# A change to a kernel

A Trainium2 kernel in raw Bass. Each change is traced through the code before it is run; then its result is given, and at the end why.

## The inputs

From the reference program:

~~~python
D_MODEL = 1024
BATCH = 1
SEQ = 256
DEPTH = 2
GRID_W = 64
N_FOURIER_GROUPS = 4
FOURIER_GROUP_DIM = D_MODEL // N_FOURIER_GROUPS
N_HEADS = 16
HEAD_DIM = D_MODEL // N_HEADS
WIN_H_MAX = 8
WIN_W = 16
D_FF_DENSE = 2816
N_EXPERTS = 8
TOP_K = 2
D_FF_EXPERT = 3584
MOE_BLOCK = 256
RMS_EPS = 1e-6
N_EVEN = (DEPTH + 1) // 2
N_ODD = DEPTH // 2
kernel_name = "hybrid_fnet_natten_moe_encoder"
_drawn_inputs = setup_inputs
def setup_inputs(seed: int = 0) -> dict:
    key = jax.random.key(seed)
    ks = jax.random.split(key, 20)
    def w(k, shape, fan_in):
        return jax.random.normal(k, shape, jnp.float32) * (fan_in ** -0.5)
    return {
        "x": jax.random.normal(ks[0], (BATCH, SEQ, D_MODEL), jnp.float32),
        "norm_mix": 1.0 + 0.02 * jax.random.normal(ks[1], (DEPTH, D_MODEL), jnp.float32),
        "norm_ffn": 1.0 + 0.02 * jax.random.normal(ks[2], (DEPTH, D_MODEL), jnp.float32),
        "fourier_w_in": w(ks[3], (N_EVEN, D_MODEL, D_MODEL), D_MODEL),
        "fourier_w_out": w(ks[4], (N_EVEN, D_MODEL, D_MODEL), D_MODEL),
        "nat_w_qkv": w(ks[5], (N_ODD, D_MODEL, 3 * D_MODEL), D_MODEL),
        "nat_rpb": 0.1 * jax.random.normal(ks[6], (N_ODD, N_HEADS, 2 * WIN_H_MAX - 1, 2 * WIN_W - 1), jnp.float32),
        "nat_w_o": w(ks[7], (N_ODD, D_MODEL, D_MODEL), D_MODEL),
        "ffn_w_gate": w(ks[8], (N_EVEN, D_MODEL, D_FF_DENSE), D_MODEL),
        "ffn_w_up": w(ks[9], (N_EVEN, D_MODEL, D_FF_DENSE), D_MODEL),
        "ffn_w_down": w(ks[10], (N_EVEN, D_FF_DENSE, D_MODEL), D_FF_DENSE),
        "router_w": w(ks[11], (N_ODD, D_MODEL, N_EXPERTS), D_MODEL),
        "router_b": 0.01 * jax.random.normal(ks[12], (N_ODD, N_EXPERTS), jnp.float32),
        "expert_w_gate": w(ks[13], (N_ODD, N_EXPERTS, D_MODEL, D_FF_EXPERT), D_MODEL),
        "expert_w_up": w(ks[14], (N_ODD, N_EXPERTS, D_MODEL, D_FF_EXPERT), D_MODEL),
        "expert_w_down": w(ks[15], (N_ODD, N_EXPERTS, D_FF_EXPERT, D_MODEL), D_FF_EXPERT),
        "final_norm": 1.0 + 0.02 * jax.random.normal(ks[16], (D_MODEL,), jnp.float32),
    }
def setup_inputs(seed=0):
    import zlib
    import numpy as np
    out = dict(_drawn_inputs(seed))
    spreads = {}
    factors = {'router_b': 4.34, 'final_norm': 2.865}
    for name, (base, spread) in spreads.items():
        noise = np.random.default_rng([zlib.crc32(name.encode()), seed]).standard_normal(out[name].shape)
        drawn = base * np.exp(spread * noise) if base else spread * noise
        out[name] = __import__('jax').numpy.asarray(drawn.astype(out[name].dtype))
    for name, factor in factors.items():
        out[name] = (out[name] * factor).astype(out[name].dtype)
    return out
~~~

## The kernel

This version passes the check below. Parts that the changes do not touch are left out, as marked.

~~~python
import concourse.bass as bass
from concourse import mybir
from contextlib import ExitStack
import numpy as np
P = 128
D = 1024
S = 256
NB = S // P
KD = D // P
GRID = 64
ROWS = S // GRID
WIN_W = 16
WIN_H_MAX = 8
HEADS = 16
# ... lines 15 to 18 left out
NE = 8
EPS = 1e-6
BANK = 512
PIECE = 2048
RAW = 7
SPLIT = 3
# ... lines 25 to 76 left out
    kind, c, half = EXPERT[j]
# ... lines 78 to 81 left out
def trunk(nc, x, norm_mix, norm_ffn, w_in, w_out, w_qkv, w_o, ffg, ffu, ffd, router_w, router_b,
          ewg, ewu, ewd, final_norm, gains_c, slide_c, dft_c, mask_c, ident_c, before_c, count_c, out):
    f32, f32r, bf16, i32 = mybir.dt.float32, mybir.dt.float32r, mybir.dt.bfloat16, mybir.dt.int32
    ALU, ACT, AX = mybir.AluOpType, mybir.ActivationFunctionType, mybir.AxisListType
    dense, at, widths = dense_pieces(w_in[0], w_out[0], ffg[0], ffu[0], ffd[0], w_qkv[0], w_o[0])
    N0 = len(dense)
    dense += [expert_source(ewg, ewu, ewd, 0, j) for j in range(SPLIT)]
# ... lines 89 to 91 left out
    raw = [sb(f"raw{i}", [P, PIECE]) for i in range(RAW)]
    w_hi = [sb(f"w_hi{i}", [P, PIECE], f32r) for i in range(SPLIT)]
    w_lo = [sb(f"w_lo{i}", [P, PIECE], f32r) for i in range(SPLIT)]
# ... lines 95 to 98 left out
    act_hi = sb("act_hi", [P, KD, S], f32r)
    act_lo = sb("act_lo", [P, KD, S], f32r)
# ... lines 101 to 103 left out
    half_power = sb("half_power", [P, NB])
    silu_g = [sb(f"silu_g{i}", [P, BANK]) for i in range(2)]
# ... lines 106 to 111 left out
    def layout(entries, off):
        made = {}
        for name, shape, dt in entries:
            made[name] = nc.alloc_sbuf_tensor_at(name, shape, dt, offset=off)
            off += width_of(shape)
        return made
    bias_l = [("bias", [P, HEADS * SHIFTS, GRID], f32)]
# ... lines 119 to 121 left out
    attn_l = bias_l + [("qT", [P, KD, S], f32), ("kT", [P, KD, S], f32),
                       ("v", [P, NB, D], f32), ("probT", [P, 2, NB * S], f32), ("neg_max", [P, 2, NB], f32),
                       ("p_sum", [P, NB, HEADS], f32), ("p_inv", [P, NB, HEADS], f32)]
    moe_l = [("gain", [P, 2, D], f32), ("hn_hi", [P, NB, D], f32r), ("hn_lo", [P, NB, D], f32r), ("xg_hi", [P, KD, P], f32r),
             ("xg_lo", [P, KD, P], f32r), ("y_hi", [P, D], f32r), ("y_lo", [P, D], f32r), ("xg", [P, D], f32), ("sel", [P, NB, P], f32r),
             ("selT", [P, NB, P], f32r), ("rw", [P, KD, NE], f32), ("rw_hi", [P, KD, NE], f32r),
             ("rw_lo", [P, KD, NE], f32r), ("rb", [P, NE], f32), ("count", [P, S], f32), ("before", [P, P], f32),
             ("ones", [P, P], bf16), ("before_h", [P, P], bf16), ("logitT", [P, S], f32), ("logit", [P, NB, NE], f32), ("top", [P, 2, NB], f32), ("eq", [P, NB, NE], f32),
             ("cand", [P, NB, NE], f32), ("idx", [P, 2, NB], f32), ("first", [P, NB, NE], f32),
             ("second", [P, NB, NE], f32), ("rest", [P, NB, NE], f32), ("used", [P, NB, NE], bf16),
             ("gap", [P, NB], f32), ("ratio", [P, NB], f32), ("den", [P, NB], f32), ("g1", [P, NB], f32),
             ("g2", [P, NB], f32), ("weight", [P, NB, NE], f32), ("slot", [P, NB, 2 * NE], f32),
             ("most", [P, 1], f32), ("flag", [P, 1], i32)]
# ... lines 135 to 137 left out
    fo, mo = (layout(l, arena_start) for l in (fourier_l, moe_l))
    behind_bias = arena_start + width_of(bias_l[0][1])
    att = layout(attn_l, arena_start)
    bias_raw = layout([("bias_raw", [P, HEADS * SHIFTS, GRID], f32)], behind_bias)["bias_raw"]
    fo |= layout([("dft_raw", [P, NB, 3 * S], f32)], arena_start + sum(width_of(shape) for _, shape, _ in fourier_l[:-1]))
    bank = {n: nc.alloc_psum_tensor(f"bank_{n}", [P, BANK], f32) for n in ("G0", "G1", "U0", "U1", "Y0", "Y1", "T0", "T1")}
    G, U, Y, T = ([bank[f"{n}0"], bank[f"{n}1"]] for n in "GUYT")
    TY = [T[0], T[1], Y[0], Y[1]]
    OTS = [G[0], G[1], U[0], Y[0]]
    def two(bk):
        return bk[:].rearrange("p (k s) -> p k s", k=2)
    def four(bk):
        return bk[:].rearrange("p (k s) -> p k s", k=4)
    def sem(name):
        return nc.alloc_semaphore(name)
    raw_in = [sem(f"raw_in{i}") for i in range(RAW)]
    hi_made, lo_made, piece_used = sem("hi_made"), sem("lo_made"), sem("piece_used")
    s_const, s_dft, s_mask, s_rout, s_gain, s_out = (sem(f"s_{n}") for n in ("const", "dft", "mask", "rout", "gain", "out"))
    s_bias = [sem(f"s_bias{step}") for step in range(BIAS_STEPS)]
    s_x = [sem(f"s_x{c}") for c in range(2)]
    h_half, sq_done, rstd_chain, rstd_done, hn_scaled, hn_done = (sem(n) for n in (
        "h_half", "sq_done", "rstd_chain", "rstd_done", "hn_scaled", "hn_done"))
    tr_done, act_hi_done, act_lo_done = sem("tr_done"), sem("act_hi_done"), sem("act_lo_done")
    dft_hi_done, dft_lo_done, u_psum, u_hi_done, u_lo_done = (sem(n) for n in ("dft_hi_done", "dft_lo_done", "u_psum", "u_hi_done", "u_lo_done"))
    pt_psum, pt_hi_done, pt_lo_done, ft_psum, ft_hi_done, ft_lo_done, fo_psum = (sem(n) for n in (
        "pt_psum", "pt_hi_done", "pt_lo_done", "ft_psum", "ft_hi_done", "ft_lo_done", "fo_psum"))
    d_gate, d_silu, d_up, d_hid, d_hidT, d_hidT_hi, d_hidT_lo, d_down, d_added = (sem("d_" + n) for n in (
        "gate", "silu", "up", "hid", "hidT", "hidT_hi", "hidT_lo", "down", "added"))
    qkv_psum, qkv_act, qkv_dve, qkT_psum, qT_act, qT_dve = (sem(n) for n in (
        "qkv_psum", "qkv_act", "qkv_dve", "qkT_psum", "qT_act", "qT_dve"))
    bias_done, a_score, a_biased, a_max, a_exp, a_inv, a_pT, a_pTcopy, a_pv, a_out, a_oT, a_ohi, a_olo, ao_psum = (sem(n) for n in (
        "bias_done", "a_score", "a_biased", "a_max", "a_exp", "a_inv", "a_pT", "a_pTcopy", "a_pv", "a_out", "a_oT", "a_ohi", "a_olo", "ao_psum"))
    logitT_done, before_done, hnr_hi, hnr_lo, rw_hi_done, rw_lo_done, ones_done, logit_psum, gap_done, ratio_done, used_done, rank_psum, flag_done, dve_chain = (sem(n) for n in (
        "logitT_done", "before_done", "hnr_hi", "hnr_lo", "rw_hi_done", "rw_lo_done", "ones_done", "logit_psum", "gap_done", "ratio_done", "used_done", "rank_psum", "flag_done", "dve_chain"))
    e_xg_act, e_xg_dve, e_xT, e_silu, e_hid, e_hidT, e_hidT_hi, e_hidT_lo, e_selT, e_selT_copy, e_sel, e_gather, e_xhi, e_xlo, e_yhi, e_ylo, e_scatter, e_added = (
        sem("e_" + n) for n in ("xg_act", "xg_dve", "xT", "silu", "hid", "hidT", "hidT_hi", "hidT_lo", "selT", "selT_copy",
                                "sel", "gather", "xhi", "xlo", "yhi", "ylo", "scatter", "added"))
    e_y, moe_done, fin_gain, fin_act, fin_dve = (sem(n) for n in ("e_y", "moe_done", "fin_gain", "fin_act", "fin_dve"))
    W0 = at["wo"][0][0]
    DC = len(widths)
    EXPERTS = {0: (0, NE), 1: (NE, 2 * NE)}
    def piece(j, E, back=0):
        return j + 1 - back if E is None else E * PER_EXPERT + (N0 + j + 1 - back)
    def slot_of(j, E, n):
        return (j if E is None else N0 + j) % n
# ... lines 183 to 188 stand in the diff
    OT = [U[0], Y[0], G[0], G[1]]
    WO = [[U[0], Y[0]], T]
    def HT(c):
        return G if c == DC - 1 else T
    def projected(eng, first_block, c, pieces, b):
        if b < NB - 1:
            eng.wait_ge(first_block, c + 1)
        else:
            eng.wait_ge(piece_used, pieces[-1] + 1)
# ... lines 198 to 200 left out
    def _(sp):
        def load(j, E, src, tiles):
            s = slot_of(j, E, RAW)
            if has_before(j, E, RAW):
                sp.wait_ge(lo_made, piece(j, E, RAW))
            sp.dma_start(raw[s][:].rearrange("p (k n) -> p k n", k=tiles), src).then_inc(raw_in[s], 16)
        for c in range(2):
            cs = slice(BANK * c, BANK * (c + 1))
            sp.dma_start(h[:, :, cs], x[0, :, cs].rearrange("(b p) d -> p b d", p=P)).then_inc(s_x[c], 16)
        for j, (src, tiles, _) in enumerate(dense):
# ... lines 211 to 213 left out
        def expert_loads(E):
            for j in range(SPLIT, PER_EXPERT + SPLIT):
                e = E % NE if j < PER_EXPERT else (E + 1) % NE
# ... lines 217 to 220 left out
        sp.wait_ge(flag_done, 1)
        over = sp.value_load(mo["flag"][0:1, 0:1], min_val=0, max_val=1)
# ... lines 223 to 230 left out
    def _(pool):
        def rstds(i):
            pool.wait_ge(sq_done, NB * (i + 1))
            nc.gpsimd.tensor_scalar(rstd[:, i], sumsq[:, i], 1.0 / D, EPS, ALU.mult, ALU.add).then_inc(rstd_chain, 1)
            pool.wait_ge(rstd_chain, i + 2)
            nc.gpsimd.tensor_tensor(rstd[:, i], rstd[:, i], half_power[:], ALU.pow).then_inc(rstd_done, 1)
        nc.gpsimd.memset(half_power[:], -0.5).then_inc(rstd_chain, 1)
        for i in range(3):
            rstds(i)
        pool.wait_ge(a_pv, HEADS)
        for n, g in enumerate((norm_ffn[1:2, :], final_norm.rearrange("(a n) -> a n", a=1))):
# ... lines 242 to 246 left out
        nc.gpsimd.memset(mo["ones"][:], 1.0).then_inc(ones_done, 1)
        nc.gpsimd.memset(mo["slot"][:], -1.0).then_inc(ones_done, 1)
        pool.wait_ge(s_gain, 32)
        for c in range(2):
            pool.wait_ge(h_half, 4 + c + 1)
            cs = slice(BANK * c, BANK * (c + 1))
            nc.gpsimd.tensor_tensor(hn[:, :, cs], h[:, :, cs], mo["gain"][:, 0:1, cs].to_broadcast([P, NB, BANK]),
# ... lines 254 to 257 left out
    def _(act):
        made = [0]
        def split_hi(j, E):
            s, w = slot_of(j, E, RAW), slot_of(j, E, SPLIT)
            rounds = 16 * (j // RAW + 1) if E is None else 16 * ((N0 + j) // RAW + 1) + E * (16 * PER_EXPERT // RAW)
            act.wait_ge(raw_in[s], rounds)
# ... lines 264 to 269 stand in the diff
                made[0] += 1
        whole = [(s_x[1], 16), (h_half, 2), (h_half, 4), (h_half, 6), (moe_done, 1)]
        def squares(i):
            act.wait_ge(*whole[i])
            if i == 0:
                act.wait_ge(s_x[0], 16)
            for b in range(NB):
                terms = mo["hn_hi"] if i >= 3 else hn
                nc.scalar.activation(terms[:, b], h[:, b], ACT.Square, accum_out=sumsq[:, i, b:b + 1]).then_inc(sq_done, 1)
        def stream_hi(i, half):
            for q in (2 * half, 2 * half + 1):
                act.wait_ge(tr_done, 4 * i + q + 1)
                for k in range(2):
                    last = nc.scalar.activation(act_hi[:, 2 * q + k], two(STREAM[i][q])[:, k], ACT.Copy,
                                                scale=gains[:, i, 2 * q + k:2 * q + k + 1])
                last.then_inc(act_hi_done, 1)
# ... lines 286 to 291 stand in the diff
        split_past(0)
        squares(0)
        act.wait_ge(rstd_done, 1)
        for c in range(2):
            split_past(at["w_in"][c][-1])
            for b in range(NB):
                projected(act, u_psum, c, at["w_in"][c], b)
                nc.scalar.activation(fo["u_hi"][:, b, BANK * c:BANK * (c + 1)], (G, U)[c][b][:], ACT.Copy,
                                     scale=rstd[:, 0, b:b + 1]).then_inc(u_hi_done, 1)
            if c == 0:
                act.wait_ge(s_dft, 16)
                nc.scalar.activation(fo["dft_hi"][:], fo["dft_raw"][:], ACT.Copy).then_inc(dft_hi_done, 1)
        for g in range(KD // 2 + 1):
            for m in (2 * g, 2 * g + 1) if g < KD // 2 else ():
# ... lines 306 to 308 left out
                nc.scalar.activation(fo["pt_hi"][:, m % PT], T[m % 2][:], ACT.Copy).then_inc(pt_hi_done, 1)
            for m in (2 * g - 2, 2 * g - 1) if g else ():
                act.wait_ge(ft_psum, m + 1)
                nc.scalar.activation(act_hi[:, m], Y[m % 2][:, :S], ACT.Copy).then_inc(ft_hi_done, 1)
        split_past(at["w_out"][0][-1] + 1)
        stream_hi(1, 0)
        split_past(at["w_out"][1][-1])
        stream_hi(1, 1)
        split_past(at["w_out"][1][-1] + 1)
        squares(1)
        def load_bias(step):
            half, rows = step // 2, HEADS * SHIFTS // 2
# ... lines 321 to 324 left out
        def dense_hidden_hi(c, blocks=range(NB)):
            for b in blocks:
# ... lines 327 to 329 left out
                nc.scalar.activation(hidT_hi[b][:, :widths[c]], HT(c)[b][:, :widths[c]], ACT.Copy).then_inc(d_hidT_hi, 1)
        act.wait_ge(rstd_done, 2)
        for c in range(DC):
            w = widths[c]
            split_past(at["gate"][c][-1])
            for b in range(NB):
# ... lines 336 to 338 left out
                nc.scalar.activation(silu_g[b][:, :w], G[b][:, :w], ACT.Silu, scale=rstd[:, 1, b:b + 1]).then_inc(d_silu, 1)
            if c:
                dense_hidden_hi(c - 1)
            split_past(at["up"][c][-1])
            if c < BIAS_STEPS:
                load_bias(c)
            if 0 < c < DC - 1:
                split_past(at["down"][c - 1][-1])
        n = at["down"][-1][-1]
        split_past(n - 2)
        dense_hidden_hi(DC - 1, [0])
        split_past(n - 1)
        dense_hidden_hi(DC - 1, [1])
        split_past(n)
        stream_hi(2, 0)
        stream_hi(2, 1)
        split_past(at["down"][-1][-1] + 1)
# ... lines 356 to 365 stand in the diff
            if 2 <= c < 4:
                act.wait_ge(qkT_psum, 2 * (c - 1))
            dst = QK[c % 2][0][:] if c < 4 else att["v"][:, 0, BANK * (c - 4):BANK * (c - 3)]
            nc.scalar.activation(dst, (G, U)[c % 2][0][:], ACT.Copy, scale=rstd[:, 2, 0:1]).then_inc(qkv_act, 1)
            if 1 <= c < 5:
                act.wait_ge(qkT_psum, 2 * c - 1)
                dst = att["qT"] if c < 3 else att["kT"]
                m = 4 * ((c - 1) % 2)
                nc.scalar.activation(dst[:, m:m + 2], two((T, Y)[(c - 1) % 2][0]), ACT.Copy).then_inc(qT_act, 1)
        split_past(W0 - 2)
        for i in range(HEADS + 2):
# ... lines 377 to 387 stand in the diff
                    act.wait_ge(a_pT, i - 1)
                for b in range(NB):
                    last = nc.scalar.activation(hid[i % 2][:, S * b:S * (b + 1)], silu_g[i % 2][:, S * b:S * (b + 1)],
                                                ACT.Exp, bias=att["neg_max"][:, i % 2, b:b + 1],
                                                accum_out=att["p_sum"][:, NB - 1 - b, i:i + 1])
                    last.then_inc(a_exp, 1)
            if 2 <= i < HEADS + 2:
                g = i - 2
                act.wait_ge(a_pT, g + 1)
# ... lines 397 to 404 stand in the diff
        stream_hi(3, 0)
        stream_hi(3, 1)
        squares(3)
        act.wait_ge(rstd_done, 4)
# ... lines 409 to 415 stand in the diff
            act.wait_ge(e_gather, 2 * E1 - 1)
            nc.scalar.activation(mo["xg"][:, :BANK], G[1][:], ACT.Copy).then_inc(e_xg_act, 1)
        def gather_hi(E1):
            for q in range(2):
                act.wait_ge(e_xT, 2 * E1 - 1 + q)
                nc.scalar.activation(mo["xg_hi"][:, 4 * q:4 * q + 4], four((G, U)[q][1]), ACT.Copy).then_inc(e_xhi, 1)
        def silu(E, c):
            act.wait_ge(piece_used, piece(AT["gate", c, 1], E))
            if c != 1:
                act.wait_ge(e_hid, E * STEPS + max(c - 1, 0))
            nc.scalar.activation(silu_g[c % 2][:], G[c % 2][:], ACT.Silu).then_inc(e_silu, 1)
        def hidden_hi(E, c):
            act.wait_ge(e_hidT, E * STEPS + (c + 1))
            if c != 1:
                act.wait_ge(piece_used, piece(AT["down", c - 2, 1] if c else -1, E))
            nc.scalar.activation(hidT_hi[c % 2][:], T[c % 2][:], ACT.Copy).then_inc(e_hidT_hi, 1)
        def result_hi(E):
            for q in range(2):
                if q == 0:
                    act.wait_ge(e_y, E + 1)
                else:
                    act.wait_ge(piece_used, piece(PER_EXPERT - 1, E))
                nc.scalar.activation(mo["y_hi"][:, BANK * q:BANK * (q + 1)], Y[q][:], ACT.Copy).then_inc(e_yhi, 1)
        def expert(E, sweep):
            for j, (kind, c, half) in enumerate(EXPERT):
# ... lines 441 to 451 left out
                split_hi(j + SPLIT, E)
# ... lines 453 to 456 left out
        act.wait_ge(flag_done, 1)
        over = act.value_load(mo["flag"][0:1, 0:1], min_val=0, max_val=1)
        with act.If(over):
            gather_copy(NE + 2)
            gather_hi(NE + 2)
# ... lines 462 to 466 left out
        nc.scalar.activation(hn[:, 0], hn[:, 0], ACT.Copy, scale=rstd[:, 4, 0:1]).then_inc(fin_act, 1)
    @block.vector
    def _(dve):
        made = [0]
        chain = [0]
        def link(ins):
            chain[0] += 1
            ins.then_inc(dve_chain, 1)
            dve.wait_ge(dve_chain, chain[0])
        def split_lo(j, E):
# ... lines 477 to 482 stand in the diff
                made[0] += 1
        def rest(out_, whole, hi):
            return nc.vector.tensor_tensor(out_, whole, hi.bitcast(f32), ALU.subtract)
        def rest_scaled(out_, whole, scale, hi):
            return nc.vector.scalar_tensor_tensor(out=out_, in0=whole, scalar=scale, in1=hi.bitcast(f32),
                                                  op0=ALU.mult, op1=ALU.subtract)
        def stream_lo(i, half):
            for q in (2 * half, 2 * half + 1):
                dve.wait_ge(act_hi_done, 4 * i + q + 1)
                for k in range(2):
                    kk = 2 * q + k
                    last = rest_scaled(act_lo[:, kk], two(STREAM[i][q])[:, k], gains[:, i, kk:kk + 1], act_hi[:, kk])
                last.then_inc(act_lo_done, 1)
        def add_projection(pieces, psum, banks, c):
            for b in range(NB):
                projected(dve, psum, c, pieces[c], b)
                part = h[:, b, BANK * c:BANK * (c + 1)]
                last = nc.vector.tensor_tensor(part, banks[b][:], part, ALU.add)
            last.then_inc(h_half, 1)
        def mask_bias(step):
            half, rows = step // 2, HEADS * SHIFTS // 2
# ... lines 504 to 515 left out
        split_past(0)
        dve.wait_ge(rstd_done, 1)
        for c in range(2):
            split_past(at["w_in"][c][-1])
            for b in range(NB):
                dve.wait_ge(u_hi_done, NB * c + b + 1)
                cs = slice(BANK * c, BANK * (c + 1))
                rest_scaled(fo["u_lo"][:, b, cs], (G, U)[c][b][:], rstd[:, 0, b:b + 1], fo["u_hi"][:, b, cs]).then_inc(u_lo_done, 1)
            if c == 0:
                dve.wait_ge(dft_hi_done, 1)
                rest(fo["dft_lo"][:], fo["dft_raw"][:], fo["dft_hi"][:]).then_inc(dft_lo_done, 1)
        for g in range(KD // 2 + 1):
            for m in (2 * g, 2 * g + 1) if g < KD // 2 else ():
                dve.wait_ge(pt_hi_done, m + 1)
                rest(fo["pt_lo"][:, m % PT], T[m % 2][:], fo["pt_hi"][:, m % PT]).then_inc(pt_lo_done, 1)
            for m in (2 * g - 2, 2 * g - 1) if g else ():
                dve.wait_ge(ft_hi_done, m + 1)
                rest(act_lo[:, m], Y[m % 2][:, :S], act_hi[:, m]).then_inc(ft_lo_done, 1)
        n = at["w_out"][0][-1]
        split_past(n)
        add_projection(at["w_out"], fo_psum, G, 0)
        split_past(n + 1)
        stream_lo(1, 0)
        split_past(n + 2)
        add_projection(at["w_out"], fo_psum, U, 1)
        stream_lo(1, 1)
        split_past(n + 3)
        def hidden_lo(c, blocks=range(NB)):
            for b in blocks:
                dve.wait_ge(d_hidT_hi, NB * c + b + 1)
                rest(hidT_lo[b][:, :widths[c]], HT(c)[b][:, :widths[c]], hidT_hi[b][:, :widths[c]]).then_inc(d_hidT_lo, 1)
        def add_down(c, blocks=range(NB)):
            for b in blocks:
                projected(dve, d_down, c, at["down"][c], b)
                for q in range(2):
                    part = h[:, b, BANK * q:BANK * (q + 1)]
                    last = nc.vector.tensor_tensor(part, (Y, T)[b][q][:], part, ALU.add)
                last.then_inc(d_added, 1)
        dve.wait_ge(rstd_done, 2)
        for c in range(DC):
            w = widths[c]
            split_past(at["gate"][c][-1])
            if c:
                hidden_lo(c - 1)
            split_past(at["up"][c][-1])
            for b in range(NB):
# ... lines 562 to 565 left out
                nc.vector.scalar_tensor_tensor(out=hid[b][:, :w], in0=U[b][:, :w], scalar=rstd[:, 1, b:b + 1],
                                               in1=silu_g[b][:, :w], op0=ALU.mult, op1=ALU.mult).then_inc(d_hid, 1)
            if 0 < c < DC - 1:
                split_past(at["down"][c - 1][-1])
# ... lines 570 to 573 left out
        split_past(n - 2)
# ... lines 575 to 578 left out
        split_past(n - 1)
        dve.wait_ge(d_added, NB * (DC - 1))
        for q in range(2):
            projected(dve, d_down, DC - 1, at["down"][-1], q)
            for b in range(NB):
                part = h[:, b, BANK * q:BANK * (q + 1)]
                last = nc.vector.tensor_tensor(part, (Y, U)[b][q][:], part, ALU.add)
            last.then_inc(h_half, 1)
            stream_lo(2, q)
        split_past(n + 1)
        dve.wait_ge(rstd_done, 3)
        for c in range(5):
            split_past(at["qkv"][c][-1])
# ... lines 592 to 595 left out
            nc.vector.tensor_scalar(dst, (G, U)[c % 2][1][:], rstd[:, 2, 1:2], None, ALU.mult).then_inc(qkv_dve, 1)
            if 1 <= c < 5:
# ... lines 598 to 600 left out
                nc.vector.tensor_copy(dst[:, m + 2:m + 4], two((T, Y)[(c - 1) % 2][1])).then_inc(qT_dve, 1)
# ... lines 602 to 605 left out
        def outputs(hg):
            hs = slice(HEADS // 2 * hg, HEADS // 2 * (hg + 1))
            dve.wait_ge(a_exp, NB * HEADS // 2 * (hg + 1))
            nc.vector.reciprocal(att["p_inv"][:, :, hs], att["p_sum"][:, :, hs]).then_inc(a_inv, 1)
            dve.wait_ge(a_inv, hg + 1)
            dve.wait_ge(a_pv, HEADS // 2 * (hg + 1))
            for b in range(NB):
                last = nc.vector.tensor_tensor(hn[:, b, BANK * hg:BANK * (hg + 1)].rearrange("p (h d) -> p h d", d=HD),
# ... lines 614 to 629 stand in the diff
                    dve.wait_ge(a_exp, NB * (i - 1))
                nc.vector.scalar_tensor_tensor(out=silu_g[i % 2][:].rearrange("p (n k) -> p n k", n=NB), in0=two(G[i % 2]), scalar=float(HD) ** -0.5,
                                               in1=head_bias(i), op0=ALU.mult,
                                               op1=ALU.add).then_inc(a_biased, 1)
# ... lines 634 to 646 stand in the diff
        add_projection(at["wo"], ao_psum, WO[0], 0)
        split_past(W0 + 2)
        stream_lo(3, 0)
        add_projection(at["wo"], ao_psum, WO[1], 1)
        stream_lo(3, 1)
        dve.wait_ge(s_rout, 64)
        nc.vector.tensor_copy(mo["before_h"][:], mo["before"][:]).then_inc(before_done, 1)
        dve.wait_ge(logit_psum, 1)
        nc.vector.tensor_copy(mo["logitT"][:NE], G[0][:NE, :S]).then_inc(logitT_done, 1)
        def token_rest(b):
            dve.wait_ge(hnr_hi, b + 1)
            rest_scaled(mo["hn_lo"][:, b], hn[:, b], rstd[:, 3, b:b + 1], mo["hn_hi"][:, b]).then_inc(hnr_lo, 1)
        dve.wait_ge(rstd_done, 4)
        dve.wait_ge(logit_psum, 2)
        full = [P, NB, NE]
        def each_token(t):
            return t.unsqueeze(2).to_broadcast(full)
        iota = mo["count"][:, 0:NE].unsqueeze(1).to_broadcast(full)
        for b in range(NB):
            link(nc.vector.scalar_tensor_tensor(out=mo["logit"][:, b], in0=G[1][:, NE * b:NE * (b + 1)], scalar=rstd[:, 3, b:b + 1],
                                                in1=mo["rb"][:], op0=ALU.mult, op1=ALU.add))
        for n, (src, one) in enumerate((("logit", "first"), ("rest", "second"))):
            link(nc.vector.tensor_reduce(mo["top"][:, n], mo[src][:], AX.X, ALU.max))
            link(nc.vector.tensor_tensor(mo["eq"][:], mo[src][:], each_token(mo["top"][:, n]), ALU.is_equal))
            link(nc.vector.scalar_tensor_tensor(out=mo["cand"][:], in0=iota, scalar=-float(NE), in1=mo["eq"][:],
                                                op0=ALU.add, op1=ALU.mult))
            link(nc.vector.tensor_reduce(mo["idx"][:, n], mo["cand"][:], AX.X, ALU.min))
            link(nc.vector.tensor_scalar(mo["idx"][:, n], mo["idx"][:, n], float(NE), None, ALU.add))
            link(nc.vector.tensor_tensor(mo[one][:], iota, each_token(mo["idx"][:, n]), ALU.is_equal))
            if n == 0:
                link(nc.vector.scalar_tensor_tensor(out=mo["rest"][:], in0=mo["first"][:], scalar=-3e38,
# ... lines 678 to 694 stand in the diff
                                               mo["slot"][:, b, bass.ds(e, 1)], None, ALU.is_equal)
            last.then_inc(e_sel, 1)
        def gather_copy(E1):
            dve.wait_ge(e_gather, 2 * E1)
            nc.vector.tensor_copy(mo["xg"][:, BANK:], U[1][:]).then_inc(e_xg_dve, 1)
        def gather_lo(E1):
            for q in range(2):
                dve.wait_ge(e_xhi, 2 * E1 - 1 + q)
                rest(mo["xg_lo"][:, 4 * q:4 * q + 4], four((G, U)[q][1]), mo["xg_hi"][:, 4 * q:4 * q + 4]).then_inc(e_xlo, 1)
        def hidden(E, c):
            dve.wait_ge(e_silu, E * STEPS + (c + 1))
            dve.wait_ge(piece_used, piece(AT["up", c, 1], E))
            if c != 1:
                dve.wait_ge(e_hidT, E * STEPS + max(c - 1, 0))
            nc.vector.tensor_tensor(hid[c % 2][:], U[c % 2][:], silu_g[c % 2][:], ALU.mult).then_inc(e_hid, 1)
        def hidden_rest(E, c):
            dve.wait_ge(e_hidT_hi, E * STEPS + (c + 1))
            rest(hidT_lo[c % 2][:], T[c % 2][:], hidT_hi[c % 2][:]).then_inc(e_hidT_lo, 1)
        def next_selection(E, e, sweep):
            dve.wait_ge(e_selT, E + 1)
            dve.wait_ge(e_scatter, 2 * E)
            nc.vector.tensor_copy(mo["selT"][:], T[1][:, :NB * P].rearrange("p (b t) -> p b t", b=NB)).then_inc(e_selT_copy, 1)
            select(sweep, e + 1)
        def result_rest(E):
            for q in range(2):
                dve.wait_ge(e_yhi, 2 * E + 1 + q)
                cs = slice(BANK * q, BANK * (q + 1))
                rest(mo["y_lo"][:, cs], Y[q][:], mo["y_hi"][:, cs]).then_inc(e_ylo, 1)
        def add_result(E, e):
            for q in range(2):
                dve.wait_ge(e_scatter, 2 * E + 1 + q)
                for b in range(NB):
                    part = h[:, b, BANK * q:BANK * (q + 1)]
                    src = T[q] if b == 0 else (G, U)[q][1]
                    last = nc.vector.scalar_tensor_tensor(out=part, in0=src[:], scalar=mo["weight"][:, b, bass.ds(e, 1)],
                                                          in1=part, op0=ALU.mult, op1=ALU.add)
            last.then_inc(e_added, 1)
        def expert(E, sweep):
            e = E - NE if sweep else E
            for j, (kind, c, half) in enumerate(EXPERT):
# ... lines 735 to 742 left out
                if (kind, c, half) == ("down", STEPS - 2, 0):
                    gather_lo(E + (sweep + 2))
                    hidden_rest(E, STEPS - 1)
                if (kind, c, half) == ("down", STEPS - 1, 1):
                    result_rest(E)
# ... lines 748 to 753 stand in the diff
        link(nc.vector.tensor_tensor(mo["g2"][:], mo["ratio"][:], mo["g1"][:], ALU.mult))
# ... lines 755 to 761 stand in the diff
            expert(E, 0)
        dve.wait_ge(flag_done, 1)
        over = dve.value_load(mo["flag"][0:1, 0:1], min_val=0, max_val=1)
        with dve.If(over):
            dve.wait_ge(e_gather, 2 * (NE + 1))
            select(1, 0)
            gather_copy(NE + 2)
            gather_lo(NE + 2)
            with dve.Fori(*EXPERTS[1]) as E:
                expert(E, 1)
            dve.wait_ge(e_added, 2 * NE)
        dve.wait_ge(e_added, NE)
# ... lines 774 to 781 left out
    def _(pe):
        def ready(j, E):
            pe.wait_ge(lo_made, piece(j, E))
        def parts(j, E, tiles):
            w = slot_of(j, E, SPLIT)
            return [t[:].rearrange("p (k n) -> p k n", k=tiles) for t in (w_hi[w], w_lo[w])]
# ... lines 788 to 791 left out
        def project(pieces, banks, width, done, before=lambda n, b: None):
            for n, j in enumerate(pieces):
                tiles = PIECE // width
                ready(j, None)
                wh, wl = parts(j, None, tiles)
                for b in range(NB):
                    before(n, b)
                    for k in range(tiles):
                        kk = tiles * n + k
                        last = three(banks[b][:, :width], act_hi[:, kk, P * b:P * (b + 1)], act_lo[:, kk, P * b:P * (b + 1)],
# ... lines 802 to 804 left out
                last.then_inc(piece_used, 1)
# ... lines 806 to 848 left out
        def channel_dft(m):
# ... lines 850 to 853 left out
            terms = [(k, part) for k in range(2) for part in range(2)]
# ... lines 855 to 876 left out
        def down(c, between=lambda: None):
            pieces = at["down"][c]
            pe.wait_ge(d_hidT_lo, NB * (c + 1))
            for b in range(NB):
# ... lines 881 to 884 left out
                for n, j in enumerate(pieces):
# ... lines 886 to 888 left out
                    for k in range(KROW):
                        kk = KROW * n + k
                        for q in range(2):
                            cs = slice(BANK * q, BANK * (q + 1))
                            last = three((Y, T)[b][q][:], hidT_hi[b][:, P * kk:P * (kk + 1)], hidT_lo[b][:, P * kk:P * (kk + 1)],
                                         wh[:, k, cs], wl[:, k, cs], kk == 0, kk == KROW * len(pieces) - 1)
                    if b == NB - 1:
                        last.then_inc(piece_used, 1)
                if b < NB - 1:
                    last.then_inc(d_down, 1)
        def last_down():
# ... lines 900 to 903 left out
            for q in range(2):
# ... lines 905 to 912 left out
                last.then_inc((d_down, piece_used)[q], 1)
# ... lines 914 to 939 left out
        for c in range(5):
# ... lines 941 to 943 left out
            project(at["qkv"][c], (G, U)[c % 2], BANK, qkv_psum, stream_second(2) if c == 0 else lambda n, b: None)
            if c:
                transpose_qk(c - 1)
        def quarter(j, half, b, bk):
            ready(j, None)
            wh, wl = parts(j, None, KH)
            for k in range(KH):
                kk = KH * half + k
                last = three(bk[:], act_hi[:, kk, P * b:P * (b + 1)], act_lo[:, kk, P * b:P * (b + 1)],
                             wh[:, k], wl[:, k], kk == 0, kk == KD - 1)
            return last
        def v_product(half, b):
            last = quarter(at["qkv"][5][half], half, b, OB[b][1])
            if b == NB - 1:
                last.then_inc(piece_used, 1)
            elif half:
                last.then_inc(qkv_psum, 1)
        def outputs_transposed(half):
            pe.wait_ge(a_out, half + 1)
            for q in (2 * half, 2 * half + 1):
                for k in range(2):
                    for b in range(NB):
                        o, kk = S * k + P * b, 2 * q + k
                        last = nc.tensor.transpose(OT[q][:, o:o + P], hn[:, b, P * kk:P * (kk + 1)], ident[:])
                last.then_inc(a_oT, 1)
        def wo_product(c, half, b):
            pe.wait_ge(a_olo, 2 * half + 2)
            last = quarter(at["wo"][c][half], half, b, WO[c][b])
            if b == NB - 1:
                last.then_inc(piece_used, 1)
# ... lines 974 to 982 left out
        for i in range(HEADS + 3):
            if i < HEADS:
# ... lines 985 to 992 left out
            if 2 <= i < HEADS + 2:
# ... lines 994 to 997 left out
                for k in range(NB):
                    for b in range(NB):
                        o, n = S * k + P * b, NB - 1 - b
                        last = nc.tensor.transpose(T[g % 2][:, o:o + P], hid[g % 2][:, S * n + P * k:S * n + P * (k + 1)], ident[:])
                last.then_inc(a_pT, 1)
            if i >= 3:
                g = i - 3
                pe.wait_ge(a_pTcopy, g + 1)
                if g == HEADS // 2:
                    pe.wait_ge(qkv_act, 6)
                    pe.wait_ge(qkv_dve, 6)
                o = HD * (g % (HEADS // 2))
                for b in range(NB):
                    for k in range(NB):
                        last = nc.tensor.matmul(OB[b][g // (HEADS // 2)][:, o:o + HD], att["probT"][:, g % 2, S * k + P * b:S * k + P * (b + 1)],
                                                att["v"][:, k, HD * g:HD * (g + 1)], start=(k == 0), stop=(k == NB - 1))
# ... lines 1014 to 1020 stand in the diff
        wo_product(1, 0, 0)
        outputs_transposed(1)
        wo_product(1, 0, 1)
        wo_product(0, 1, 0)
        wo_product(0, 1, 1)
# ... lines 1026 to 1030 left out
        for k in range(KD):
            pe.wait_ge(act_lo_done, 4 * 3 + k // 2 + 1)
            last = three(G[0][:NE, :S], mo["rw_hi"][:, k], mo["rw_lo"][:, k], act_hi[:, k], act_lo[:, k], k == 0, k == KD - 1)
        last.then_inc(logit_psum, 1)
        pe.wait_ge(logitT_done, 1)
        for b in range(NB):
            last = nc.tensor.transpose(G[1][:, NE * b:NE * (b + 1)], mo["logitT"][:NE, P * b:P * (b + 1)], ident[:NE, :NE])
        last.then_inc(logit_psum, 1)
        pe.wait_ge(used_done, 1)
# ... lines 1040 to 1057 stand in the diff
                for k in range(4):
                    kk = 4 * q + k
                    last = nc.tensor.transpose((G, U)[q][1][:, P * k:P * (k + 1)], mo["xg"][:, P * kk:P * (kk + 1)], ident[:])
                last.then_inc(e_xT, 1)
        def expert(E, sweep):
            def columns(kind, c, bk):
                for half in range(2):
# ... lines 1065 to 1072 left out
                    last.then_inc(piece_used, 1)
            def hidden_transposes(c):
# ... lines 1075 to 1079 left out
                for k in range(BANK // P):
                    last = nc.tensor.transpose(T[c % 2][:, P * k:P * (k + 1)], hid[c % 2][:, P * k:P * (k + 1)], ident[:])
                last.then_inc(e_hidT, 1)
            def down(c, half):
# ... lines 1084 to 1093 left out
                for k, q in order:
                        kk = KROW * half + k
                        cs = slice(BANK * q, BANK * (q + 1))
                        last = three(Y[q][:], hidT_hi[c % 2][:, P * kk:P * (kk + 1)], hidT_lo[c % 2][:, P * kk:P * (kk + 1)],
                                     wh[:, k, cs], wl[:, k, cs], c == 0 and kk == 0, c == STEPS - 1 and kk == BANK // P - 1)
                        if (c, half, k, q) == (STEPS - 1, 1, KROW - 1, 0):
                            last.then_inc(e_y, 1)
                last.then_inc(piece_used, 1)
            for c in range(STEPS):
# ... lines 1103 to 1109 left out
                if c == 0:
                    pe.wait_ge(e_added, E)
                    pe.wait_ge(e_sel, E + (sweep + 1))
                    for b in range(NB):
                        last = nc.tensor.transpose(T[1][:, P * b:P * (b + 1)], mo["sel"][:, b].bitcast(f32), ident[:])
# ... lines 1115 to 1119 left out
                columns("up", c, U[c % 2])
# ... lines 1121 to 1125 left out
            gather()
# ... lines 1127 to 1133 left out
            pe.wait_ge(e_xlo, 2 * (E + (sweep + 2)))
            for q in range(2):
                pe.wait_ge(e_ylo, 2 * E + 1 + q)
                for b in range(NB):
                    cs = slice(BANK * q, BANK * (q + 1))
                    bk = T[q] if b == 0 else (G, U)[q][1]
# ... lines 1140 to 1148 stand in the diff
        pe.wait_ge(flag_done, 1)
        over = pe.value_load(mo["flag"][0:1, 0:1], min_val=0, max_val=1)
        with pe.If(over):
            pe.wait_ge(e_added, NE)
            pe.wait_ge(e_sel, NE + 2)
            gather()
            transpose_tokens(NE + 2)
# ... lines 1156 to 1162 left out
def shape_constants():
# ... lines 1164 to 1169 left out
    before = np.triu(np.ones((P, P), np.float32), 1)
    count = np.tile(np.arange(S, dtype=np.float32), (P, 1))
    return {"dft": dft, "mask": mask, "ident": np.eye(P, dtype=np.float32), "before": before, "count": count}
def kernel(**inputs):
# ... lines 1174 to 1177 left out
    slide = np.zeros((2, HEADS, SHIFTS, SLIDE), np.float32)
    for half in range(2):
        d0 = WIN_H_MAX - 1 - (ROWS - 2) - half
        slide[half, :, :, GRID - WIN_W:GRID - WIN_W + RPB_W] = inputs["nat_rpb"][0][:, d0:d0 + SHIFTS, ::-1]
    slide = slide.reshape(2, HEADS * SHIFTS, SLIDE)
# ... lines 1183 to 1187 left out
    for i, (shape, dtype) in enumerate(_OUTS):
# ... lines 1189 to 1192 left out
~~~

## The check

Each version is built for the chip and then run in the instruction-level simulator with its race detector on. The run must end, and the outputs must be finite and agree with the reference within bounds. A version can fail by a data race, a semaphore race, a deadlock, NaN or inf, wrong values, a read of memory that it has not written, or a refusal by the build. The simulator fills memory that was never written with NaN and refuses most reads of bytes that still belong to an earlier tile. The race detector takes semaphore waits and drains, with what follows from them, as order. Queue order serves between TensorE's matmuls and transposes, except in the row-tile case below; on another engine it does not order a compute instruction's write after an earlier compute instruction's read, whatever the distance. It also counts as data races, when nothing orders them, two engines on one PSUM bank and 32-partition quadrant, reads included; two matmuls from different row tiles of one tiling mode into one bank and quadrant; and two Pool instructions in which different Q7 cores both read or both write the same 16 partitions, the cores being counted from each operand's start partition. A wait on an engine's compute instruction covers its earlier compute instructions. Most reads of SBUF or PSUM bytes last written under another tensor's name are refused, padding included.

## Change 1, to the kernel above

~~~diff
--- before.py
+++ after.py
@@ -183,6 +183,8 @@
     def has_before(j, E, back):
         return E is not None or j >= back
     STREAM = [TY, TY, TY, OTS]
+    PARTS = PIECE // BANK
+    FIRST_PART = 5
     OB = [U, Y]
     QK = layout([(f"qk{i}{b}", [P, BANK], f32) for i in range(2) for b in range(NB)], hidT_start)
     QK = [[QK[f"qk{i}{b}"] for b in range(NB)] for i in range(2)]
@@ -264,6 +266,15 @@
             if has_before(j, E, SPLIT):
                 act.wait_ge(piece_used, piece(j, E, SPLIT))
             nc.scalar.activation(w_hi[w][:], raw[s][:], ACT.Copy).then_inc(hi_made, 1)
+        def split_part(j, part):
+            s, w, cs = slot_of(j, None, RAW), slot_of(j, None, SPLIT), slice(BANK * part, BANK * (part + 1))
+            if part == 0:
+                act.wait_ge(raw_in[s], 16 * (j // RAW + 1))
+                act.wait_ge(piece_used, piece(j, None, SPLIT))
+            last = nc.scalar.activation(w_hi[w][:, cs], raw[s][:, cs], ACT.Copy)
+            if part == PARTS - 1:
+                last.then_inc(hi_made, 1)
+                made[0] += 1
         def split_past(n):
             while made[0] < min(n + SPLIT, N1):
                 split_hi(made[0], None)
@@ -286,6 +297,8 @@
         act.dma_start(ident[:], ident_c).then_inc(s_const, 16)
         act.dma_start(gains[:], gains_c).then_inc(s_const, 16)
         act.dma_start(mask[:], mask_c).then_inc(s_mask, 16)
+        act.wait_ge(rstd_chain, 1)
+        nc.scalar.activation(silu_g[0][:, :NB], half_power[:], ACT.Copy)
         act.wait_ge(s_const, 32)
         stream_hi(0, 0)
         stream_hi(0, 1)
@@ -356,10 +369,9 @@
         squares(2)
         act.wait_ge(rstd_done, 3)
         act.wait_ge(bias_done, BIAS_STEPS)
-        def outputs_hi(half):
-            for q in (2 * half, 2 * half + 1):
-                act.wait_ge(a_oT, q + 1)
-                nc.scalar.activation(act_hi[:, 2 * q:2 * q + 2], two(OT[q]), ACT.Copy).then_inc(a_ohi, 1)
+        def output_hi(q):
+            act.wait_ge(a_oT, q + 1)
+            nc.scalar.activation(act_hi[:, 2 * q:2 * q + 2], two(OT[q]), ACT.Copy).then_inc(a_ohi, 1)
         for c in range(5):
             split_past(at["qkv"][c][-1])
             projected(act, qkv_psum, c, at["qkv"][c], 0)
@@ -377,11 +389,8 @@
             if i == 4:
                 projected(act, qkv_psum, 5, at["qkv"][5], 0)
                 nc.scalar.activation(att["v"][:, 0, BANK:], U[1][:], ACT.Copy, scale=rstd[:, 2, 0:1]).then_inc(qkv_act, 1)
-                split_past(W0 - 1)
-            if i == 6:
-                split_past(W0)
-            if i == HEADS:
-                outputs_hi(0)
+            if 0 <= i - FIRST_PART < 2 * PARTS:
+                split_part(W0 + 1 + (i - FIRST_PART) // PARTS, (i - FIRST_PART) % PARTS)
             if i < HEADS:
                 act.wait_ge(a_max, i + 1)
                 if i >= 2:
@@ -397,8 +406,11 @@
                 if g >= 2:
                     act.wait_ge(a_pv, g - 1)
                 nc.scalar.activation(att["probT"][:, g % 2], T[g % 2][:], ACT.Copy).then_inc(a_pTcopy, 1)
+            if i in (HEADS - 3, HEADS - 2):
+                output_hi(i - (HEADS - 3))
+        output_hi(2)
+        output_hi(3)
         split_past(W0 + 1)
-        outputs_hi(1)
         act.wait_ge(s_rout, 64)
         nc.scalar.activation(mo["rw_hi"][:], mo["rw"][:], ACT.Copy).then_inc(rw_hi_done, 1)
         split_past(W0 + 2)
@@ -409,7 +421,7 @@
         act.wait_ge(hn_done, 2)
         for b in range(NB):
             nc.scalar.activation(mo["hn_hi"][:, b], hn[:, b], ACT.Copy, scale=rstd[:, 3, b:b + 1]).then_inc(hnr_hi, 1)
-        split_past(at["wo"][1][-1] + 1)
+        split_past(W0 + 4)
         act.wait_ge(gap_done, 1)
         nc.scalar.activation(mo["ratio"][:], mo["gap"][:], ACT.Exp).then_inc(ratio_done, 1)
         def gather_copy(E1):
@@ -477,6 +489,14 @@
             s, w = slot_of(j, E, RAW), slot_of(j, E, SPLIT)
             dve.wait_ge(hi_made, piece(j, E))
             nc.vector.tensor_tensor(w_lo[w][:], raw[s][:], w_hi[w][:].bitcast(f32), ALU.subtract).then_inc(lo_made, 1)
+        def split_part(j, part):
+            s, w, cs = slot_of(j, None, RAW), slot_of(j, None, SPLIT), slice(BANK * part, BANK * (part + 1))
+            if part == 0:
+                dve.wait_ge(hi_made, piece(j, None))
+            last = nc.vector.tensor_tensor(w_lo[w][:, cs], raw[s][:, cs], w_hi[w][:, cs].bitcast(f32), ALU.subtract)
+            if part == PARTS - 1:
+                last.then_inc(lo_made, 1)
+                made[0] += 1
         def split_past(n):
             while made[0] < min(n + SPLIT, N1):
                 split_lo(made[0], None)
@@ -614,16 +634,20 @@
                                                OB[b][hg][:].rearrange("p (h d) -> p h d", d=HD),
                                                att["p_inv"][:, b, hs].unsqueeze(2).to_broadcast([P, HEADS // 2, HD]), ALU.mult)
             last.then_inc(a_out, 1)
+        def output_lo(q):
+            dve.wait_ge(a_ohi, q + 1)
+            rest(act_lo[:, 2 * q:2 * q + 2], two(OT[q]), act_hi[:, 2 * q:2 * q + 2]).then_inc(a_olo, 1)
         split_past(W0 - 2)
         for i in range(HEADS):
             if i == 4:
                 projected(dve, qkv_psum, 5, at["qkv"][5], 1)
                 nc.vector.tensor_scalar(att["v"][:, 1, BANK:], Y[1][:], rstd[:, 2, 1:2], None, ALU.mult).then_inc(qkv_dve, 1)
-                split_past(W0 - 1)
-            if i == 6:
-                split_past(W0)
-            if i == HEADS // 2 + 4:
+            if 0 <= i - FIRST_PART - 1 < 2 * PARTS:
+                split_part(W0 + 1 + (i - FIRST_PART - 1) // PARTS, (i - FIRST_PART - 1) % PARTS)
+            if i == HEADS // 2 + 3:
                 outputs(0)
+            if i in (HEADS - 2, HEADS - 1):
+                output_lo(i - (HEADS - 2))
             if i < HEADS:
                 dve.wait_ge(a_score, i + 1)
                 if i >= 2:
@@ -634,13 +658,9 @@
                 dve.wait_ge(a_biased, i + 1)
                 nc.vector.tensor_reduce(att["neg_max"][:, i % 2], silu_g[i % 2][:].rearrange("p (b k) -> p b k", b=NB),
                                         AX.X, ALU.max, negate=True).then_inc(a_max, 1)
-        def outputs_lo(half):
-            for q in (2 * half, 2 * half + 1):
-                dve.wait_ge(a_ohi, q + 1)
-                rest(act_lo[:, 2 * q:2 * q + 2], two(OT[q]), act_hi[:, 2 * q:2 * q + 2]).then_inc(a_olo, 1)
-        outputs_lo(0)
         outputs(1)
-        outputs_lo(1)
+        output_lo(2)
+        output_lo(3)
         split_past(W0 + 1)
         dve.wait_ge(rw_hi_done, 1)
         rest(mo["rw_lo"][:], mo["rw"][:], mo["rw_hi"][:]).then_inc(rw_lo_done, 1)
@@ -678,17 +698,13 @@
                                                     in1=mo["logit"][:], op0=ALU.mult, op1=ALU.add))
         nc.vector.tensor_tensor(mo["used"][:], mo["first"][:], mo["second"][:], ALU.add).then_inc(used_done, 1)
         nc.vector.tensor_tensor(mo["gap"][:], mo["top"][:, 1], mo["top"][:, 0], ALU.subtract).then_inc(gap_done, 1)
-        token_rest(0)
-        token_rest(1)
         dve.wait_ge(used_done, 1)
         dve.wait_ge(rank_psum, 1)
         dve.wait_ge(ones_done, 2)
         slots = mo["slot"][:, :, 0:NE]
-        link(nc.vector.scalar_tensor_tensor(out=slots, in0=U[1][:, 0:NB * NE].rearrange("p (b e) -> p b e", b=NB),
+        link(nc.vector.scalar_tensor_tensor(out=slots, in0=T[1][:, 0:NB * NE].rearrange("p (b e) -> p b e", b=NB),
                                             scalar=1.0, in1=mo["used"][:], op0=ALU.add, op1=ALU.mult))
         link(nc.vector.tensor_scalar(slots, slots, -1.0, None, ALU.add))
-        link(nc.vector.tensor_reduce(mo["most"][:], U[1][:, NB * NE:(NB + 1) * NE], AX.X, ALU.max))
-        nc.vector.tensor_scalar(mo["flag"][:], mo["most"][:], float(P), None, ALU.is_gt).then_inc(flag_done, 1)
         def select(sweep, e):
             for b in range(NB):
                 last = nc.vector.tensor_scalar(mo["sel"][:, b], mo["count"][:, P * sweep:P * (sweep + 1)],
@@ -748,6 +764,10 @@
                     add_result(E, e)
                 split_lo(j + SPLIT, E)
         select(0, 0)
+        token_rest(0)
+        token_rest(1)
+        link(nc.vector.tensor_reduce(mo["most"][:], T[1][:, NB * NE:(NB + 1) * NE], AX.X, ALU.max))
+        nc.vector.tensor_scalar(mo["flag"][:], mo["most"][:], float(P), None, ALU.is_gt).then_inc(flag_done, 1)
         dve.wait_ge(ratio_done, 1)
         link(nc.vector.tensor_scalar(mo["den"][:], mo["ratio"][:], 1.0, None, ALU.add))
         link(nc.vector.reciprocal(mo["g1"][:], mo["den"][:]))
@@ -755,7 +775,7 @@
         link(nc.vector.tensor_tensor(mo["first"][:], mo["first"][:], each_token(mo["g1"][:]), ALU.mult))
         link(nc.vector.tensor_tensor(mo["second"][:], mo["second"][:], each_token(mo["g2"][:]), ALU.mult))
         link(nc.vector.tensor_tensor(mo["weight"][:], mo["first"][:], mo["second"][:], ALU.add))
-        split_past(W0 + 3)
+        split_past(W0 + 4)
         gather_copy(1)
         gather_lo(1)
         with dve.Fori(*EXPERTS[0]) as E:
@@ -1014,7 +1034,7 @@
                 last.then_inc(a_pv, 1)
             if i < 3:
                 v_product((i + 1) // 2, (i + 1) % 2)
-            if i == HEADS - 2:
+            if i == HEADS - 4:
                 outputs_transposed(0)
             if i in (HEADS, HEADS + 1):
                 wo_product(0, 0, i - HEADS)
@@ -1040,18 +1060,21 @@
         pe.wait_ge(before_done, 1)
         pe.wait_ge(ones_done, 2)
         used = mo["used"][:].rearrange("p b e -> p (b e)")
-        nc.tensor.matmul(U[1][:, 0:NE], mo["before_h"][:], used[:, 0:NE], start=True, stop=True)
-        nc.tensor.matmul(U[1][:, NE:2 * NE], mo["before_h"][:], used[:, NE:2 * NE], start=True, stop=False)
-        nc.tensor.matmul(U[1][:, NE:2 * NE], mo["ones"][:], used[:, 0:NE], start=False, stop=True)
-        nc.tensor.matmul(U[1][:, 2 * NE:3 * NE], mo["ones"][:], used[:, 0:NE], start=True, stop=False)
-        nc.tensor.matmul(U[1][:, 2 * NE:3 * NE], mo["ones"][:], used[:, NE:2 * NE], start=False, stop=True).then_inc(rank_psum, 1)
-        def gather():
-            for q in range(2):
-                terms = [(b, part) for b in range(NB) for part in ("hn_hi", "hn_lo")]
-                for n, (b, part) in enumerate(terms):
+        nc.tensor.matmul(T[1][:, 0:NE], mo["before_h"][:], used[:, 0:NE], start=True, stop=True)
+        nc.tensor.matmul(T[1][:, NE:2 * NE], mo["before_h"][:], used[:, NE:2 * NE], start=True, stop=False)
+        nc.tensor.matmul(T[1][:, NE:2 * NE], mo["ones"][:], used[:, 0:NE], start=False, stop=True)
+        nc.tensor.matmul(T[1][:, 2 * NE:3 * NE], mo["ones"][:], used[:, 0:NE], start=True, stop=False)
+        nc.tensor.matmul(T[1][:, 2 * NE:3 * NE], mo["ones"][:], used[:, NE:2 * NE], start=False, stop=True).then_inc(rank_psum, 1)
+        def gather(E1=None):
+            terms = [(part, b) for part in ("hn_hi", "hn_lo") for b in range(NB)]
+            for n, (part, b) in enumerate(terms):
+                if E1 == 1 and part == "hn_lo":
+                    pe.wait_ge(hnr_lo, b + 1)
+                for q in range(2):
                     last = nc.tensor.matmul((G, U)[q][1][:], mo["sel"][:, b], mo[part][:, b, BANK * q:BANK * (q + 1)],
                                             start=(n == 0), stop=(n == len(terms) - 1))
-                last.then_inc(e_gather, 1)
+                    if n == len(terms) - 1:
+                        last.then_inc(e_gather, 1)
         def transpose_tokens(E1):
             for q in range(2):
                 pe.wait_ge((e_xg_act, e_xg_dve)[q], E1)
@@ -1140,9 +1163,9 @@
                     nc.tensor.matmul(bk[:], mo["selT"][:, b], mo["y_hi"][:, cs], start=True, stop=False)
                     last = nc.tensor.matmul(bk[:], mo["selT"][:, b], mo["y_lo"][:, cs], start=False, stop=True)
                 last.then_inc(e_scatter, 1)
-        pe.wait_ge(hnr_lo, NB)
+        pe.wait_ge(hnr_hi, NB)
         pe.wait_ge(e_sel, 1)
-        gather()
+        gather(1)
         transpose_tokens(1)
         with pe.Fori(*EXPERTS[0]) as E:
             expert(E, 0)
~~~

### Trace

1. The diff in order.
 - Adds `PARTS = PIECE // BANK` = 4 and `FIRST_PART = 5`.
 - ACT gets `split_part`: `w_hi` in four 512-column parts, with `hi_made` raised on part 3.
 - ACT gets an early Copy of `half_power` into `silu_g[0][:, :NB]`.
 - `outputs_hi(half)` becomes `output_hi(q)` (`act_hi`, `a_oT`, `a_ohi`).
 - The ACT attention loop drops `split_past(W0 - 1)`, `split_past(W0)` and `outputs_hi(0)`. It gains `split_part` at the trip head and `output_hi` at the tail of trips 13 and 14.
 - ACT's last `split_past` is renamed to `W0 + 4`.
 - DVE gets `split_part` (`w_lo`, `hi_made`, `lo_made`) and `output_lo(q)`. Its loop changes alike, and `outputs(0)` moves from trip 12 to trip 11.
 - DVE `token_rest` and the flag move behind `select(0, 0)`. Ranks are read from `T[1]` instead of `U[1]`, and `split_past(W0 + 3)` becomes `W0 + 4`.
 - PE `outputs_transposed(0)` moves from trip 14 to trip 12. The rank matmuls go to `T[1]`, `gather` interleaves the two banks, and its first call waits on `hnr_hi`, then on `hnr_lo` per block.

2. Early Copy on ACT. It reads `half_power`, written by the Pool `memset` that raises `rstd_chain` to 1, and `act.wait_ge(rstd_chain, 1)` stands in front. Only Pool increments that semaphore in the printed lines. The next write of `silu_g[0]` follows `act.wait_ge(rstd_done, 1)`. Pool raises that after waiting for ACT's later `sq_done`, which covers the Copy. Ordered.

3. Piece counts entering the attention loop. `split_past(n)` runs `while made[0] < min(n + SPLIT, N1)`. With `split_past(W0 - 2)` on ACT and on DVE, `made` becomes W0 + 1: pieces 0 to W0 are split. `hi_made` has one increment per piece, so it tops out at W0 + 1 when ACT enters the loop. The same holds for `lo_made`.

4. ACT's schedule of parts. The guard `0 <= i - FIRST_PART < 2 * PARTS` covers i = 5 to 12. Piece W0+1 gets parts 0, 1, 2, 3 at i = 5, 6, 7, 8. Piece W0+2 gets them at i = 9, 10, 11, 12. The start waits ask for `piece_used` ≥ W0-1 and ≥ W0. These are the two `at["qkv"][5]` pieces, used by `v_product` on PE trips 0 and 2, so they are met. The increment sits under `if part == PARTS - 1`, so `hi_made` reaches W0+2 only at ACT trip 8.

5. DVE's schedule of parts. The guard uses `i - FIRST_PART - 1`, giving i = 6 to 13. At i = 6 the call is `split_part(W0 + 1, 0)`. Part 0 does `dve.wait_ge(hi_made, piece(j, None))`, and `piece(W0+1, None)` = W0 + 2. DVE runs one trip behind ACT per part, but it waits for the whole piece. Can ACT reach trip 8 while DVE stands at the head of trip 6?

6. ACT between trips 5 and 8. At each trip below `HEADS` it executes `act.wait_ge(a_max, i + 1)` after its part.
 - Trip 5: part 0, then `a_max` ≥ 6. DVE trip 5 has no part, and its `tensor_reduce` gives the sixth increment. Passed.
 - Trip 6: part 1, then `a_max` ≥ 7. The seventh increment is the `tensor_reduce(... negate=True).then_inc(a_max, 1)` of DVE trip 6.
 - In DVE trip 6 that reduce comes after `split_part`, `dve.wait_ge(a_score, i + 1)` and the `a_biased` line.
 So DVE trip 6 waits for `hi_made` = W0+2, which comes from ACT trip 8. ACT trip 6 waits for `a_max` = 7, which comes from behind that DVE wait.

7. Does another increment break the cycle? `hi_made` is raised only by `split_hi` and `split_part`, both on ACT. The `split_past` calls that used to run in trips 4 and 6 are removed, and the next is `split_past(W0 + 1)` after the loop. `a_max` is raised only by the DVE reduce, once per trip. Both engines issue their instruction streams in order, and a blocking wait holds all that follows. Nothing closes this: ACT stops at `a_max` = 6 of 7, and DVE at `hi_made` = W0+1 of W0+2. PE then starves as well.

8. Is the DVE wait perhaps already met because ACT split more pieces earlier? The last ACT call in the qkv loop is `split_past(at["qkv"][4][-1])`. With `at["qkv"][5]` taking W0-2 and W0-1, that makes W0 pieces, and `split_past(W0 - 2)` adds one. If ACT had already split W0+1, the `split_part(W0 + 1, ...)` calls would duplicate it. The passing code likewise reached W0+2 only with `split_past(W0 - 1)` at i = 4. The count stands.

9. Output moves, had the loop run on. PE trip 12 waits for `a_out` 1 from DVE trip 11, which needs `a_pv` 8 from PE trip 10 (g = 7). ACT trip 13's `output_hi(0)` needs `a_oT` 1 from PE trip 12, and DVE trip 14's `output_lo(0)` needs `a_ohi` 1 from ACT trip 13. No cycle there.

10. Ranks in `T[1]`. DVE reads the count columns after `select(0, 0)`. PE's next `T[1]` write is in `expert`, behind `transpose_tokens(1)`, which waits for `e_xg_dve` ≥ 1. DVE raises that in `gather_copy(1)` after the flag, so the read comes first. In `gather`, the interleaved groups lie in different banks, `G[1]` and `U[1]`, so one group's `first_mm` clears no bits of the other: the Trainium skill's PSUM page confines a clear to the output's own bank.

11. `split_past(W0 + 4)` on DVE. If `N1` is `N0 + SPLIT` = W0+7, both engines now split all seven pieces from W0 to W0+6. The old DVE argument W0+3 would give W0+6. The line defining `N1` is left out, so the old count is not judged. The new DVE count equals ACT's, and piece W0+6 needs only `wo` piece W0+3 used.

12. Weighing. The part copies, early Copy, `T[1]` and gather edits show no fault in the printed lines. The split of `hi_made` per whole piece, against a per-part DVE schedule one trip later, forms a certain circular wait on every schedule: ACT trip 6 on `a_max` 7, DVE trip 6 on `hi_made` W0+2. The operands are ordinary slices, so no build refusal is evident before it. The forecast is a hang in the attention loop at i = 6.

Verdict before the run: it deadlocks (chance of passing: 3 in 100).

### Result

The version deadlocked.

~~~text
DeadlockException: Deadlock detected!
simulate(): machine quiescent with 30 timeline(s) still parked — deadlock:
  Core 0: ACT waits for DVE, DVE waits for ACT.
  The program has branches, so an instruction said to be still to come may never run.
  Core 0: ACT is stuck at I-1347 (EventSemaphore, just before kernel.py:399): a_max (Sem161) is 6 and must be >= 7. DVE I-2500 (TensorReduce, kernel.py:659) would add 1, but comes 3 instructions after I-2495, where DVE is stuck; 9 more instructions would add to it.
  Core 0: DVE is stuck at I-2495 (TensorTensor, kernel.py:496): hi_made (Sem107) is 54 and must be >= 55. ACT I-1361 (Activation, kernel.py:274) would add 1, but comes 11 instructions after I-1347, where ACT is stuck; 89 more instruct
~~~

## Trying a fix

Steps 5 to 7 found this fault. ACT stands at `a_max` 6 of 7 and DVE at `hi_made` 54 of 55, inside `split_part`; the DVE line is cut at its end. A repair must publish each ACT part, so that DVE can follow one trip later.

~~~diff
--- before.py
+++ after.py
@@ -186,4 +186,5 @@
     PARTS = PIECE // BANK
     FIRST_PART = 5
+    part_made = sem("part_made")
     OB = [U, Y]
     QK = layout([(f"qk{i}{b}", [P, BANK], f32) for i in range(2) for b in range(NB)], hidT_start)
@@ -273,4 +274,6 @@
                 act.wait_ge(piece_used, piece(j, None, SPLIT))
             last = nc.scalar.activation(w_hi[w][:, cs], raw[s][:, cs], ACT.Copy)
+            if part < PARTS - 1:
+                last.then_inc(part_made, 1)
             if part == PARTS - 1:
                 last.then_inc(hi_made, 1)
@@ -492,5 +495,7 @@
         def split_part(j, part):
             s, w, cs = slot_of(j, None, RAW), slot_of(j, None, SPLIT), slice(BANK * part, BANK * (part + 1))
-            if part == 0:
+            if part < PARTS - 1:
+                dve.wait_ge(part_made, (PARTS - 1) * (j - W0 - 1) + part + 1)
+            else:
                 dve.wait_ge(hi_made, piece(j, None))
             last = nc.vector.tensor_tensor(w_lo[w][:, cs], raw[s][:, cs], w_hi[w][:, cs].bitcast(f32), ALU.subtract)
~~~

ACT raises `part_made` at trips 5 to 7 and 9 to 11, to 6 in all; DVE asks for 1 to 6 at trips 6 to 8 and 10 to 12, and for `hi_made` at trips 9 and 13. Each wait names an ACT part of the trip before, so the cycle is gone and `hi_made` keeps one increment per piece. One more semaphore is needed. The moved outputs and the expert prologue, never reached, could hide another fault; a pass is likely. Chance of passing: 84 in 100.

The patched version passed the check.

The pass confirms that per-part counts break the cycle and that the moved outputs, the ranks in `T[1]` and the new gather order, which the hang had kept out of reach, fit the check together; none was tested alone, and the patched version was not run on a chip. The patch cures the fault, keeps DVE one trip behind ACT, and gives up only one more semaphore. The word "must" in the try is too strong: going back to whole pieces at the head of the same trip on both engines, as in the passing code, would remove this cycle too, at the price of the parts. No other printed place needs mending.

## Why change 1 failed

The deciding rule is that each engine takes its instructions in order and stops at a wait, so an increment placed behind a wait cannot help to meet it. Before the change both engines split whole pieces at the head of the same trip, ACT ahead of its `a_max` wait. A chip would hang too (not run); the Trainium skill's page on debugging hangs lists unsatisfiable semaphore waits as a cause.

The trace in hindsight. The forecast of a deadlock was right. Step 6 decided it, on the counts of steps 3 to 5, which hold; the message puts W0 at 53. Step 8's doubt about pieces split earlier is settled by the reported count of `hi_made`. Step 11's count depends on `N1`, whose definition is left out. The first run stopped before the places of steps 9 to 11; the patched version leaves those lines unchanged and passes.

To carry over. When whole-piece work is spread in parts over loop trips, compare the trip in which the producer raises its semaphore with the trip of the consumer's first wait, and check whether the producer must first pass a wait that only the consumer's later instructions can meet, directly or through another engine.
